# A change to a kernel

A Trainium2 kernel in Tile. Each change is traced through the code before it is run; then its result is given, and at the end why.

## The inputs

From the reference program:

~~~python
D_MODEL = 1024
BATCH = 1
SEQ = 1024
DEPTH = 1
DEC_BATCH = 1
DEC_SEQ = 64
PAST_LEN = 512
CHUNK = 64
N_META = 16
HEAD_DIM = 64
D_ATT = D_MODEL // 2
D_CONV = D_MODEL - D_ATT
N_HEADS = D_ATT // HEAD_DIM
N_KV = 2
GROUP = N_HEADS // N_KV
KV_DIM = N_KV * HEAD_DIM
WINDOW = 128
BAND_CHUNKS = -(-WINDOW // CHUNK) + 1
CONV_W = 31
RMS_EPS = 1e-6
LN_EPS = 1e-5
ATTN_SCALE = HEAD_DIM ** -0.5
SPLIT_IDX = [D_ATT, D_ATT + KV_DIM, D_ATT + 2 * KV_DIM, 2 * D_ATT + 2 * KV_DIM,
             2 * D_ATT + 2 * KV_DIM + 2 * D_CONV]
D_IN = 2 * D_ATT + 2 * KV_DIM + 3 * D_CONV
kernel_name = "hymba_swa_sink_conformer_conv_stream_step"
_drawn_inputs = setup_inputs
def setup_inputs(seed: int = 0) -> dict:
    key = jax.random.key(seed)
    ks = jax.random.split(key, 18)
    rows = min(WINDOW, PAST_LEN)
    f32 = jnp.float32
    nrm = lambda k, shp: jax.random.normal(k, shp, f32)
    return {
        "x_prompt": nrm(ks[0], (BATCH, SEQ, D_MODEL)),
        "x_sample": nrm(ks[1], (DEC_BATCH, DEC_SEQ, D_MODEL)),
        "cache_k": nrm(ks[2], (DEPTH, DEC_BATCH, rows, N_KV, HEAD_DIM)),
        "cache_v": nrm(ks[3], (DEPTH, DEC_BATCH, rows, N_KV, HEAD_DIM)),
        "state_conv": 0.5 * nrm(ks[4], (DEPTH, DEC_BATCH, CONV_W - 1, D_CONV)),
        "meta_tokens": nrm(ks[5], (N_META, D_MODEL)),
        "g_pre": 1.0 + 0.05 * nrm(ks[6], (DEPTH, D_MODEL)),
        "w_in": nrm(ks[7], (DEPTH, D_MODEL, D_IN)) * D_MODEL ** -0.5,
        "sinks": 0.5 * nrm(ks[8], (DEPTH, N_HEADS)),
        "g_att": 1.0 + 0.05 * nrm(ks[9], (DEPTH, D_ATT)),
        "conv_w": nrm(ks[10], (DEPTH, CONV_W, D_CONV)) * CONV_W ** -0.5,
        "ln_g": 1.0 + 0.05 * nrm(ks[11], (DEPTH, D_CONV)),
        "ln_b": 0.02 * nrm(ks[12], (DEPTH, D_CONV)),
        "w_pw": nrm(ks[13], (DEPTH, D_CONV, D_CONV)) * D_CONV ** -0.5,
        "g_conv": 1.0 + 0.05 * nrm(ks[14], (DEPTH, D_CONV)),
        "w_out": nrm(ks[15], (DEPTH, D_ATT + D_CONV, D_MODEL)) * (D_ATT + D_CONV) ** -0.5,
        "g_post": 1.0 + 0.05 * nrm(ks[16], (DEPTH, D_MODEL)),
    }
def setup_inputs(seed=0):
    import zlib
    import numpy as np
    out = dict(_drawn_inputs(seed))
    spreads = {}
    factors = {'sinks': 8.0, 'ln_b': 5.586}
    for name, (base, spread) in spreads.items():
        noise = np.random.default_rng([zlib.crc32(name.encode()), seed]).standard_normal(out[name].shape)
        drawn = base * np.exp(spread * noise) if base else spread * noise
        out[name] = __import__('jax').numpy.asarray(drawn.astype(out[name].dtype))
    for name, factor in factors.items():
        out[name] = (out[name] * factor).astype(out[name].dtype)
    return out
~~~

## The kernel

This version passes the check below. Parts that the changes do not touch are left out, as marked.

~~~python
from contextlib import ExitStack, contextmanager
import numpy as np
import concourse.bass as bass
import concourse.tile as tile
from concourse import mybir
from concourse.masks import make_identity
from concourse._compat import with_exitstack
F32 = mybir.dt.float32
F32R = mybir.dt.float32r
AF = mybir.ActivationFunctionType
ALU = mybir.AluOpType
P = 128
D = 1024
SEQ = 1024
DEC = 64
META = 16
NTOK = SEQ + DEC + META
NQ = SEQ + DEC
KT = D // P
HD = 64
NH = 8
W = 31
LEFT = W - 1
UW = LEFT + SEQ + LEFT + DEC
HW = UW - LEFT
SOFF = SEQ + LEFT
CH = ((0, 384), (384, 768), (768, NTOK))
LNC = ((0, 280), (280, 560), (560, 840), (840, HW))
LNR = ((0, 384), (384, 768), (768, HW))
NCHUNK = SEQ // HD
MB = META + 2
PB = MB + 2 * HD
NKEY = 3 * HD + MB
RMS_EPS = 1e-6
LN_EPS = 1e-5
QT, AT, BT, GAT, GBT = 0, 4, 8, 12, 16
KM, VM = 20, 21
PW = 22
WORDER = [AT, BT, AT + 1, BT + 1, KM, AT + 2, BT + 2, VM, AT + 3, BT + 3] + [
    QT, QT + 1, QT + 2, QT + 3, GBT, GBT + 1, GBT + 2, GAT, GAT + 1, GBT + 3, GAT + 2, GAT + 3, PW, PW + 1]
@with_exitstack
def layer_kernel(ctx: ExitStack, tc: tile.TileContext, x, x_fm, w_in, w_pw, w_out, vec, g_post,
# ... lines 43 to 46 left out
    def prio(p):
        old = tc.cur_priority
        tc.cur_priority = p
        yield
        tc.cur_priority = old
    keep = tc.keep_in_program_order
    pinned = [True]
    class Engine:
        def __init__(self, engine):
            self.engine = engine
        def __getattr__(self, name):
            op = getattr(self.engine, name)
            def call(*a, **k):
                ins = op(*a, **k)
                return keep(ins) if pinned[0] else ins
            return call
    act, dve, pool = Engine(nc.scalar), Engine(nc.vector), Engine(nc.gpsimd)
    def mm(*a, **k):
        return tc.keep_in_program_order(nc.tensor.matmul(*a, **k))
    def tp(*a, **k):
        return tc.keep_in_program_order(nc.tensor.transpose(*a, **k))
    const = ctx.enter_context(tc.tile_pool(name="const", bufs=1))
    bigp = ctx.enter_context(tc.tile_pool(name="bigp", bufs=1))
    wp = ctx.enter_context(tc.tile_pool(name="wp", bufs=2))
    m4 = ctx.enter_context(tc.tile_pool(name="m4", bufs=2))
    sm = ctx.enter_context(tc.tile_pool(name="sm", bufs=2))
    psum = ctx.enter_context(tc.tile_pool(name="psum", bufs=1, space=bass.MemoryType.PSUM))
    def ps_tile(tag, bufs, name):
        return psum.tile([P, 512], F32, tag=tag, bufs=bufs, name=name)
    def chunks(ap):
        return ap.rearrange("p (c q) -> p c q", q=HD)
    def mm_ps(name):
        return ps_tile("mm", 3, name)
    def qtile(name, shape, dt=F32):
        return sm.tile(list(shape), dt, tag="qb", bufs=1, name=name)
    def any_ps(i, name):
        return ps_tile(*(("mm", 3), ("s", 2), ("pt", 2))[i % 3], name)
    def slot(tag, name, shape=(P, 1152), dt=F32):
        return m4.tile(list(shape), dt, tag=tag, bufs=4 if tag == "B" else 2, name=name)
    URG = -100000
    ident = const.tile([P, P], F32, name="ident")
    make_identity(nc, ident)
    ones_m = const.tile([P, P], F32, name="ones_m")
    dve.memset(ones_m, 1.0 / 512.0)
    small = const.tile([P, 21], F32, name="small")
# ... lines 92 to 96 left out
    vt = const.tile([P, 28 + 4 * W], F32, name="vec_t")
    bias = const.tile([P, 2, 4, NKEY], F32, name="bias")
    vE = const.tile([P, P], F32, name="vE")
    vO = const.tile([P, P], F32, name="vO")
    vtok = sm.tile([P, 9, P], F32, tag="vT", bufs=1, name="vtok")
    H = const.tile([P, 4, HW], F32, name="H")
# ... lines 103 to 107 left out
    def conv_w(i, j):
        return vt[:, 28 + i * W + j:29 + i * W + j]
# ... lines 110 to 112 left out
    def load_raw(p, parts=((0, KT),)):
        if p < len(WORDER) and (p not in raws or parts[0][0]):
            m = WORDER[p]
            src = w_in[m] if m < PW else w_pw[m - PW]
            if not parts[0][0]:
                raws[p] = wp.tile([P, KT, P], F32, tag="wraw", bufs=2, name=f"wraw{m}") if p != 2 else None
            for a, b in parts:
                if p == 2:
                    dst = halves[a] = sm.tile([P, 4, P], F32, tag="asq", bufs=2, name=f"wraw{m}_{a}")
                else:
                    dst = raws[p][:, a:b]
                nc.sync.dma_start(dst, src[:, a * P:b * P].rearrange("p (k c) -> p k c", c=P))
    def split_w(p, on_dve=False, dst=None, a=0, b=KT):
        hi_w(p, on_dve, dst, a, b)
        lo_w(p, a, b)
    def hi_w(p, on_dve=False, dst=None, a=0, b=KT):
        m = WORDER[p]
        load_raw(p)
        if not a:
            pre[m] = dst or (wp.tile([P, KT, P], F32R, tag="whi", name=f"whi{m}"),
                             wp.tile([P, KT, P], F32R, tag="wlo", name=f"wlo{m}"))
        raw, hi = halves[a] if p == 2 else raws[p][:, a:b], pre[m][0][:, a:b]
        if on_dve:
            dve.tensor_copy(hi, raw)
        else:
            act.activation(hi, raw, AF.Copy)
    def lo_w(p, a=0, b=KT):
        hi, lo = (t[:, a:b] for t in pre[WORDER[p]])
        raw = halves[a] if p == 2 else raws[p][:, a:b]
        dve.tensor_tensor(out=lo, in0=raw, in1=hi.bitcast(F32), op=ALU.subtract)
    def ahead(mi, n):
        p = WORDER.index(mi)
        if n == 0:
            load_raw(p + 2)
        if n == (0 if AT <= mi < BT else 2 if BT <= mi < GAT else 1):
            split_w(p + 1)
    KG = ((0, 3), (3, 6), (6, KT))
    xT = [bigp.tile([P, KT, 2, b - a], F32R, tag=f"big{n}", name=f"xT{n}") for n, (a, b) in enumerate(CH)]
# ... lines 151 to 155 left out
    xk = sm.tile([P, 1008], F32, tag="kT", bufs=1, name="xk")
    xs = sm.tile([P, 672], F32, tag="sq", bufs=1, name="xs")
    Hflat = H.rearrange("p a b -> p (a b)")
    def width(n):
        return CH[n][1] - CH[n][0]
    def load_x(n, g, parts=None):
        w = width(n)
        a, b = KG[g]
        if (n, g) not in xg:
            t = slot(("T", "P", "B")[g], f"x{n}_{g}") if n < 2 else (xk, vtok.rearrange("p t c -> p (t c)"), xs)[g]
            xg[n, g] = t[:, :(b - a) * w].rearrange("p (k t) -> p k t", t=w)
        o = KT * CH[n][0]
        for c, d in parts or ((a, b),):
            keep(nc.sync.dma_start(xg[n, g][:, c - a:d - a], x_fm[:, o + c * w:o + d * w].rearrange("p (k t) -> p k t", t=w)))
    def x_tiles(n):
        w = width(n)
        return [(j, o, min(P, w - o)) for j, o in enumerate(range(0, w, P))]
    def load_rows(n, *tiles):
        for j in tiles:
            _, o, w = x_tiles(n)[j]
            s = len(rows) % 4
            t = rows[n, j] = Hflat[:w, s * D:(s + 1) * D]
            keep(nc.sync.dma_start(t, x[CH[n][0] + o:CH[n][0] + o + w]))
    def square_rows(n, j):
        if j == 0:
            rx[n] = sm.tile([P, 4], F32, tag="rln", bufs=2, name=f"rx{n}")
            pool.memset(rx[n], 1.0)
        t = rows[n, j]
        w = t.shape[0]
        out = xT[2].rearrange("p k s t -> p (k s t)")[:w, :D]
        act.activation(out, t, AF.Square, accum_out=rx[n][:w, j:j + 1])
    def stat_x(n):
        r = rx[n]
        dve.tensor_scalar(out=r[:, :3], in0=r[:, :3], scalar1=1.0 / D, scalar2=RMS_EPS, op0=ALU.mult, op1=ALU.add)
        pool.tensor_tensor(out=r[:, :3], in0=r[:, :3], in1=mhalf.broadcast_to([P, 3]), op=ALU.pow)
    def split_x(n, k):
        hi_x(n, k)
        lo_x(n, k)
    def hi_x(n, k):
        src = xg[n, k // 3][:, k % 3]
        hi = xT[n][:, k, 0, :]
        act.activation(hi, src, AF.Copy, scale=g_pre[:, k:k + 1])
    def lo_x(n, k):
        src = xg[n, k // 3][:, k % 3]
        hi, lo = xT[n][:, k, 0, :], xT[n][:, k, 1, :]
        dve.scalar_tensor_tensor(out=lo, in0=src, scalar=g_pre[:, k:k + 1], in1=hi.bitcast(F32),
                                 op0=ALU.mult, op1=ALU.subtract)
    def rstd_of(dst, ss, r, n):
        dve.tensor_scalar(out=ss[:r, 0:1], in0=ss[:r, 0:1], scalar1=1.0 / n, scalar2=RMS_EPS,
                                op0=ALU.mult, op1=ALU.add)
        pool.tensor_tensor(out=dst[:r], in0=ss[:r, 0:1], in1=mhalf[:r], op=ALU.pow)
    def renorm(k):
        xf = xg[0, k // 3][:, k % 3]
        dve.scalar_tensor_tensor(out=xf, in0=xf, scalar=g_pre[:, k:k + 1], in1=rbc[0], op0=ALU.mult, op1=ALU.mult)
    def resplit(g):
        a, b = KG[g]
        xf = xg[0, g]
        hi, lo = xT[0][:, a:b, 0, :], xT[0][:, a:b, 1, :]
        act.activation(hi, xf, AF.Copy)
        dve.tensor_tensor(out=lo, in0=xf, in1=hi.bitcast(F32), op=ALU.subtract)
    def diag_x(n):
        r = rx[n]
        diag[n] = sm.tile([P, 384], F32, tag="gate", bufs=7, name=f"xd{n}")
        for j, o, w in x_tiles(n):
            dve.tensor_scalar(out=diag[n][:, o:o + w], in0=ident[:, :w], scalar1=r[:, j:j + 1],
                              scalar2=512.0, op0=ALU.mult, op1=ALU.mult)
    def bcast_x(n):
        w = width(n)
        ps = ps_tile("pt", 2, f"xr{n}")
        mm(ps[:, :w], lhsT=ones_m, rhs=diag[n][:, :w], start=True, stop=True)
        rbc[n] = ps[:, :w]
        if n == 0:
            rbc[n] = sm.tile([P, 384], F32, tag="gate", bufs=7, name="rbc")
            act.activation(rbc[n], ps[:, :w], AF.Copy)
    def scale_x(n, g):
        a, b = KG[g]
        dve.tensor_tensor(out=xg[n, g], in0=xg[n, g],
                          in1=rbc[n].unsqueeze(1).broadcast_to([P, b - a, width(n)]), op=ALU.mult)
    KS = [(k, s) for k in range(KT) for s in range(3)]
    SK = [(k, s) for k in range(KT) for s in range(2)] + [(k, 2) for k in range(KT)]
    HK = [(k, s) for k in range(KT) for s in (0, 2, 1)]
    def unit(mi, n, done, seq=None, ps=None):
        c0, c1 = CH[n]
        if mi not in (KM, VM) and not (AT <= mi < GAT):
            c1 = min(c1, NQ)
        wd = c1 - c0
        box = []
        first = seq is not None
        seq = seq or (KS if n else SK)
        def step(k, s):
            def go():
                if not box:
                    box.append(ps_tile(*ps, f"g{mi}_{n}") if ps else mm_ps(f"g{mi}_{n}"))
                    if not first:
                        ahead(mi, n)
                hi, lo = pre[mi]
                lw, part = ((hi, 0), (hi, 1), (lo, 0))[s]
                mm(box[0][:, :wd], lhsT=lw[:, k, :], rhs=xT[n][:, k, part, :wd],
                   start=((k, s) == seq[0]), stop=((k, s) == seq[-1]))
                if (k, s) == seq[-1]:
                    with prio(URG):
                        done(box[0], n, c0, c1)
            return go
        return [step(k, s) for k, s in seq]
    queue = []
    taps = []
    pace = [9.2, 0]
    def tick():
        if taps:
            pace[1] += 1
            if pace[1] >= pace[0]:
                pace[1] -= pace[0]
                f, j = taps.pop(0)
                f(j)
    def fill(k):
        for _ in range(min(k, len(queue))):
            queue.pop(0)()
            tick()
    def drain():
        fill(len(queue))
    def ucols(c0, c1):
        out = []
        for a, b, off in ((0, SEQ, LEFT), (SEQ, NQ, 2 * LEFT), (NQ, NTOK, LEFT - NTOK)):
            s, e = max(c0, a), min(c1, b)
            if s < e:
                out.append((s, e, s + off))
        return out
    us = {}
    late = []
    def ab_units(i, seqs=(None,) * 3, bps=(("s", 2),) * 3):
        out = []
        pas = {}
        sgs = {}
        def start():
            us[i] = u = slot("B", f"u{i}")
            dve.memset(u[:, 0:LEFT - META], 0.0)
            nc.sync.dma_start(u[:, LEFT + SEQ:LEFT + SEQ + LEFT], stateT[:, i, :])
        def done_a(ps, n, c0, c1):
            if n == 0:
                start()
            pas[n] = ps
            if n in sgs:
                glu(sgs[n], n, c0, c1)
        def done_b(pb, n, c0, c1):
            if n or i > 1:
                sg = new_sg(n)
                act.activation(sg[:, :c1 - c0], pb[:, :c1 - c0], AF.Sigmoid)
                sgs[n] = sg
                if n in pas:
                    glu(sg, n, c0, c1)
                return
            box = []
            def first():
                sg = new_sg(n)
                box.append(sg)
                dve.tensor_tensor(out=sg, in0=pb[:, :384], in1=rbc[0], op=ALU.mult)
                act.activation(sg, sg, AF.Sigmoid)
            def second():
                dve.tensor_tensor(out=box[0], in0=box[0], in1=rbc[0], op=ALU.mult)
                glu(box[0], n, c0, c1)
            late.extend((first, second))
        def new_sg(n):
            return sm.tile([P, 384], F32, tag="gate", bufs=7, name=f"sg{i}_{n}")
        def glu(sg, n, c0, c1):
            u = us[i]
            for s, e, o in ucols(c0, c1):
                dve.tensor_tensor(out=u[:, o:o + e - s], in0=pas[n][:, s - c0:e - c0],
                                        in1=sg[:, s - c0:e - c0], op=ALU.mult)
            if n == 2:
                conv(i)
        for n in range(3):
            out.append((unit(AT + i, n, done_a, seqs[n]), unit(BT + i, n, done_b, seqs[n], bps[n])))
        return out
    def conv_outs(i):
        u = us[i]
        ps = ps_tile("pt", 2, f"uo{i}")
        tp(ps[:LEFT, 0:P], u[:, SEQ:SEQ + LEFT], ident)
        tp(ps[:LEFT, P:2 * P], u[:, UW - LEFT:UW], ident)
        so = sm.tile([P, 2 * P], F32, tag="gate", bufs=7, name=f"uso{i}")
        act.activation(so[:LEFT], ps[:LEFT, :2 * P], AF.Copy)
        nc.sync.dma_start(nc_p[:, i * P:(i + 1) * P], so[:LEFT, 0:P])
        nc.sync.dma_start(nc_s[:, i * P:(i + 1) * P], so[:LEFT, P:2 * P])
    def conv(i):
        u = us[i]
        h = H[:, i, :]
        def tap(j):
            if j == 0:
                keep(dve.tensor_scalar(out=h, in0=u[:, 0:HW], scalar1=conv_w(i, 0), scalar2=None,
                                             op0=ALU.mult))
            else:
                keep(dve.scalar_tensor_tensor(out=h, in0=u[:, j:j + HW], scalar=conv_w(i, j), in1=h,
                                                    op0=ALU.mult, op1=ALU.add))
        taps.extend([(tap, j) for j in range(W)])
    def gtile(name):
        return sm.tile([P, 384], F32, tag="gate", bufs=7, name=name)
    rln = {}
    def ln_pre(n):
        a, b = LNR[n]
        hc = H[:, :, a:b]
        t = sqc[:, a:b]
        dve.tensor_tensor(out=t, in0=hc[:, 0], in1=hc[:, 1], op=ALU.add)
        dve.tensor_tensor(out=t, in0=t, in1=hc[:, 2], op=ALU.add)
        dve.tensor_tensor(out=t, in0=t, in1=hc[:, 3], op=ALU.add)
    def ln_mean(n):
# ... lines 360 to 372 left out
    def ln_tiles(n):
        a, b = LNR[n]
        return [(j, o, min(P, b - a - o)) for j, o in enumerate(range(0, b - a, P))]
    def ln_var(n):
        a, b = LNR[n]
        ps = mm_ps(f"var{n}")
        r = rln[n] = sm.tile([P, 4], F32, tag="rln", bufs=2, name=f"rln{n}")
        dve.memset(r, 1.0)
        for j, o, w in ln_tiles(n):
            mm(ps[:w, 2 * j:2 * j + 2], lhsT=sqc[:, a + o:a + o + w], rhs=ones_m[:, 0:2], start=True, stop=True)
        for j, o, w in ln_tiles(n):
            dve.tensor_scalar(out=r[:w, j:j + 1], in0=ps[:w, 2 * j:2 * j + 1], scalar1=LN_EPS,
                                    scalar2=None, op0=ALU.add)
        nt = len(ln_tiles(n))
        pool.tensor_tensor(out=r[:, :nt], in0=r[:, :nt], in1=mhalf.broadcast_to([P, nt]), op=ALU.pow)
    def ln_diag(n):
        a, b = LNR[n]
        d = sqc[:, a:b]
        for j, o, wt in ln_tiles(n):
            dve.tensor_scalar(out=d[:, o:o + wt], in0=ident[:, :wt], scalar1=rln[n][:, j:j + 1],
                                    scalar2=512.0, op0=ALU.mult, op1=ALU.mult)
    def ln_scale(n):
        a, b = LNR[n]
        w = b - a
        hc = H[:, :, a:b]
        ps = mm_ps(f"rstd{n}")
        mm(ps[:, :w], lhsT=ones_m, rhs=sqc[:, a:b], start=True, stop=True)
        dve.tensor_tensor(out=hc, in0=hc, in1=ps[:, :w].unsqueeze(1).broadcast_to([P, 4, w]),
                                op=ALU.mult)
    def silu(n):
        a, b = LNC[n]
        for i in range(4):
            act.activation(H[:, i, a:b], H[:, i, a:b], AF.Silu, scale=ln_g[:, i:i + 1], bias=ln_b[:, i:i + 1])
    def split_z(n):
        a, b = LNC[n]
        w = b - a
        hc = H[:, :, a:b]
        zh = slot("T", f"zh{n}", (P, 4, 280), F32R)
        zl = slot("P", f"zl{n}", (P, 4, 280), F32R)
        dve.tensor_copy(zh[:, :, :w], hc)
        dve.tensor_tensor(out=zl[:, :, :w], in0=hc, in1=zh[:, :, :w].bitcast(F32), op=ALU.subtract)
        zs[n] = zh, zl
    def pointwise(n, m, wpw):
# ... lines 416 to 418 left out
        hi, lo = wpw[m // 2]
# ... lines 420 to 425 left out
        with prio(URG):
# ... lines 427 to 429 left out
            else:
                t = sm.tile([P, 384], F32, tag="gate", bufs=7, name=f"csq{n}_{m}")
                act.activation(t[:, :w], ps[:, :w], AF.Square)
                pool.tensor_tensor(out=sqc[:, a:b], in0=sqc[:, a:b], in1=t[:, :w], op=ALU.add)
    def row_rstd(src, r, dst, name, ps):
        for o in range(0, P, r):
            mm(ps[o:o + r, 0:2], lhsT=src, rhs=ones_m[:, 0:2], start=True, stop=True)
        r = P
        t = sm.tile([P, 1], F32, tag="rr", bufs=2, name=name + "t")
        dve.tensor_scalar(out=t[:r], in0=ps[:r, 0:1], scalar1=RMS_EPS, scalar2=None,
                                op0=ALU.add)
        pool.tensor_tensor(out=dst[:r], in0=t[:r], in1=mhalf[:r], op=ALU.pow)
# ... lines 442 to 444 left out
    def split_keys():
        kx = sm.tile([P, 2, 4 * PB + NKEY], F32R, tag="sq", bufs=1, name="kx")
        ky = sm.tile([P, 2, 2 * HD + 4 * PB], F32R, tag="kT", bufs=1, name="ky")
        meta = kTb[:, NQ:NTOK]
        half = 4 * 2 * HD
        def pairs(t, a, lo, hi):
            return t[:, a:a + 4 * PB].rearrange("p (b w) -> p b w", w=PB)[:, :, lo:hi]
        for t, o, a, more in ((kx, 0, 0, ((4 * PB, kc), (4 * PB + 2 * HD, meta), (4 * PB + 2 * HD + MB, kTb[:, SEQ:NQ]))),
                              (ky, half, 2 * HD, ((0, kTb[:, half - 2 * HD:half]),))):
            hi, lo = t[:, 0], t[:, 1]
            todo = [(kTb[:, o:o + half].rearrange("p (b w) -> p b w", w=2 * HD),
                     *(pairs(u, a, MB, PB) for u in (hi, lo))),
                    (meta.unsqueeze(1).broadcast_to([P, 4, META]), *(pairs(u, a, 0, META) for u in (hi, lo)))]
            todo += [(src, *(u[:, c:c + src.shape[1]] for u in (hi, lo))) for c, src in more]
            for src, h, l in todo:
                act.activation(h, src, AF.Copy)
                dve.tensor_tensor(out=l, in0=src, in1=h.bitcast(F32), op=ALU.subtract)
            for u in (hi, lo):
                pool.tensor_copy(pairs(u, a, META, MB), zero.unsqueeze(1).broadcast_to([P, 4, 2]))
                if t is kx:
                    c = 4 * PB + 2 * HD + META
                    pool.tensor_copy(u[:, c:c + 2], zero.broadcast_to([P, 2]))
        return kx, ky
    def window(c):
        if c == NCHUNK:
            return kxy[0], 4 * PB, 0
        if c < 2:
            return kxy[0], 0, HD * (2 - c)
        o = PB * ((c - 2) // 2) + HD * (c % 2)
        return (kxy[0], o + MB, 0) if c < 8 else (kxy[1], o - 3 * PB, 0)
    def att_prep(c):
        qs = kqs[c] = sm.tile([P, 2, 4, HD], F32R, tag="qs", bufs=2, name=f"qs{c}")
        act.activation(qs[:, 0], qb[:, c], AF.Copy)
        dve.tensor_tensor(out=qs[:, 1], in0=qb[:, c], in1=qs[:, 0].bitcast(F32), op=ALU.subtract)
    def att_scores(c):
        kt, k0, lo = window(c)
        qs = kqs.pop(c)
        sps = [ps_tile("s", 2, f"s{c}_{g}") for g in range(2)]
        for j in range(2):
            for n, (kp, qp) in enumerate(((0, 0), (0, 1), (1, 0))):
                for g in range(2):
                    gs = slice(g * HD, (g + 1) * HD)
                    mm(sps[g][:, j * 256 + lo:j * 256 + NKEY],
                       lhsT=qs[gs, qp, 2 * j:2 * j + 2, :].rearrange("p t q -> p (t q)"),
                       rhs=kt[gs, kp, k0:k0 + NKEY - lo], start=n == 0, stop=n == 2)
        T = slot("T", f"T{c}", (P, 4, NKEY))
        st = sm.tile([P, 12], F32, tag="st", bufs=2, name=f"st{c}")
        att[c] = lo, T
        for j in range(2):
            for g in range(2):
                i = 2 * g + j
                keep(dve.tensor_tensor_reduce(
                    out=T[:, i, lo:], in0=sps[g][:, j * 256 + lo:j * 256 + NKEY],
                    in1=bias[:, c % 2, i, lo:], scale=-0.125, scalar=3.0e38, op0=ALU.add, op1=ALU.min,
                    accum_out=st[:, i:i + 1]))
        def exps():
            for i in (0, 2, 1, 3):
                act.activation(T[:, i, lo:], T[:, i, lo:], AF.Exp, scale=-1.0,
                               bias=st[:, i:i + 1], accum_out=st[:, 4 + i:5 + i])
        def norm():
            keep(dve.reciprocal(st[:, 8:12], st[:, 4:8]))
            for i in range(4):
                act.activation(T[:, i, lo:], T[:, i, lo:], AF.Copy, scale=st[:, 8 + i:9 + i])
        return exps, norm
    avs = {}
    def att_v(c):
        if c % 2 == 0:
            nc.sync.dma_start(vE[MB:MB + HD], vtok[:HD, c // 2])
            avs[c] = [(NKEY, vE)]
            if c:
                avs[c].insert(0, (2 * HD, vcache if c == NCHUNK else vtok[:, c // 2 - 1]))
        else:
            if c > 1:
                nc.sync.dma_start(vO[:HD], vtok[HD:, c // 2 - 1])
            avs[c] = [(HD + MB, vO if c > 1 else vE), (NKEY, vtok[:, c // 2])]
    def att_transpose(c):
        lo, T = att[c]
        pt = slot("P", f"PT{c}", (P, 2, 512))
        att[c] = []
        for n, (end, v) in enumerate(avs.pop(c)):
            k = end - lo
            ps = ps_tile("pt", 2, f"p{'ab'[n]}{c}")
            for i in range(4):
                tp(ps[:k, i * P:(i + 1) * P], T[:, i, lo:end], ident)
            if n == 0 or c == NCHUNK or c < 8:
                act.activation(pt[:k, n, :], ps[:k, :], AF.Copy)
            else:
                dve.tensor_copy(pt[:k, n, :], ps[:k, :])
            att[c].append((k, v, pt[:, n]))
            lo = end
    def att_values(c):
        sample = c == NCHUNK
        av = ps_tile("av", 1, f"av{c}")
        last = len(att[c]) - 1
        for n, (k, v, pt) in enumerate(att[c]):
            for g in range(2):
                mm(av[g * HD:(g + 1) * HD, :256], lhsT=v[:k, g * HD:(g + 1) * HD],
                   rhs=pt[:k, g * 256:(g + 1) * 256], start=n == 0, stop=n == last)
        av4 = av[:, :256].rearrange("p (t q) -> p t q", t=4)
        act.activation(qb[:, c], av4, AF.Copy)
        Tt = c // 2
        if Tt not in asq:
            asq[Tt] = sm.tile([P, 4, P], F32, tag="asq", bufs=2, name=f"asq{Tt}")
        o = (c % 2) * HD
        act.activation(asq[Tt][:, :, o:o + HD], qb[:, c], AF.Square)
        if c % 2 or sample:
            w = HD if sample else P
            s = asq[Tt]
            pool.tensor_tensor(out=s[:, 0:2, :w], in0=s[:, 0:2, :w], in1=s[:, 2:4, :w], op=ALU.add)
            pool.tensor_tensor(out=s[:, 0, :w], in0=s[:, 0, :w], in1=s[:, 1, :w], op=ALU.add)
    def att_stats(Tt):
        w = HD if Tt == 8 else P
        row_rstd(asq[Tt][:, 0, :w], w, ra[:, Tt:Tt + 1], f"ra{Tt}", mm_ps(f"ra{Tt}"))
    warm_ps = ps_tile("av", 1, "warm_ps")
    for _ in range(11):
        mm(warm_ps[:, :P], lhsT=ident, rhs=ident, start=True, stop=True)
    keep(nc.sync.dma_start(vt, vec))
    h1, h2 = (0, 4), (4, KT)
    load_x(0, 0, [(0, 1)])
    load_raw(0, [h1])
    load_raw(1, [h1])
    load_x(0, 0, [(1, 3)])
    load_x(0, 1, [(3, 5)])
    load_raw(0, [h2])
    load_raw(1, [h2])
    load_x(0, 1, [(5, 6)])
    load_x(0, 2)
    load_raw(2, [h1, h2])
    load_rows(1, 0, 1, 2)
    wq = qtile("wq", (P, 4, KT, P), F32R)
    FIRST = ([(k, s) for k in range(3) for s in range(2)] + [(k, 2) for k in range(3)]
             + [(k, s) for k in range(3, 6) for s in range(2)] + [(3, 2)]
             + [(k, s) for k in range(6, 8) for s in range(2)] + [(k, 2) for k in range(4, 8)])
    (a0, b0), (a1, b1) = ([list(u) for u in zip(*ab_units(0, (FIRST, HK, HK), (("s", 2), ("av", 1), ("s", 2))))],
                          [list(u) for u in zip(*ab_units(1, (HK, HK, HK)))])
    def run(*units, at={}):
        for i, fs in enumerate(zip(*units)):
            for f in at.get(i, ()):
                f()
            for f in fs:
                f()
                tick()
    def call(f, *a, **k):
        return lambda: f(*a, **k)
    def by(u, m):
        return [lambda fs=u[i:i + m]: [f() for f in fs] for i in range(0, len(u), m)]
    S, N, L, H_, L_ = split_x, scale_x, call, hi_x, lo_x
    Q = square_rows
    HW_, LW = hi_w, lo_w
    hi_x(0, 0)
    hi_w(0, b=4)
    hi_w(1, True, b=4)
    lo_x(0, 0)
    run(a0[0], b0[0], at={
        0: [L(S, 0, 1), L(S, 0, 2), L(LW, 0, b=4), L(LW, 1, b=4)],
        6: [L(S, 0, 3), L(S, 0, 4), L(HW_, 0, a=4), L(HW_, 1, True, a=4), L(S, 0, 5)],
        9: [L(S, 0, 6), L(S, 0, 7), L(LW, 0, a=4), L(LW, 1, a=4), L(load_raw, 3, [h1, h2])]
        + [L(load_x, 1, g) for g in range(3)] + [L(load_rows, 0, 0)],
        16: [L(split_w, 2, dst=(wq[:, 0], wq[:, 1]), b=4), L(split_w, 2, a=4)]})
    run(a1[0], at={
        0: [L(Q, 1, 0), L(Q, 1, 1), L(split_w, 3, dst=(wq[:, 2], wq[:, 3]), b=4), L(split_w, 3, a=4), L(Q, 1, 2), L(load_rows, 0, 1, 2)] + [L(load_x, 2, g) for g in range(3)]
        + [L(load_rows, 2, 0)],
        18: [L(stat_x, 1)]})
    run(b1[0], at={
        0: [L(diag_x, 1)],
        12: [L(bcast_x, 1), L(N, 1, 0)] + [L(H_, 1, k) for k in range(3)],
        18: [L(L_, 1, k) for k in range(3)] + [L(Q, 0, 0), L(load_rows, 2, 1), L(N, 1, 1), L(Q, 0, 1), L(load_rows, 2, 2)]})
    load_raw(4)
    load_raw(5)
    run(by(a0[1], 3), by(b0[1], 3), at={
        0: [L(H_, 1, 3), L(H_, 1, 4), L(H_, 1, 5), L(L_, 1, 3), L(L_, 1, 4), L(Q, 0, 2)],
        2: [L(stat_x, 0), L(L_, 1, 5), L(N, 1, 2), L(H_, 1, 6), L(H_, 1, 7)],
        4: [L(L_, 1, 6), L(diag_x, 0), L(L_, 1, 7)],
        6: [L(bcast_x, 0)], 7: [L(lambda: late[0]()), L(lambda: late[2]())]})
    late[1]()
    late[3]()
    run(b1[1], at={2: [L(Q, 2, 0), L(Q, 2, 1), L(Q, 2, 2)], 8: [L(stat_x, 2)]})
    run(a1[1], at={
        0: [L(diag_x, 2)],
        2: [L(bcast_x, 2), L(N, 2, 0)] + [L(H_, 2, k) for k in range(3)],
        4: [L(L_, 2, k) for k in range(3)] + [L(N, 2, 1)],
        8: [L(S, 2, k) for k in range(3, 6)] + [L(N, 2, 2)],
        16: [L(S, 2, k) for k in range(6, 8)]})
    run(by(a0[2], 3), by(b0[2], 3), at={
        0: [L(renorm, k) for k in range(3)], 2: [L(resplit, 0)] + [L(renorm, k) for k in range(3, 6)],
        4: [L(resplit, 1)] + [L(renorm, k) for k in range(6, 8)], 6: [L(resplit, 2)]})
    run(a1[2])
    run(b1[2], at={0: [L(split_w, 4)]})
    qb = qtile("qb", (P, NCHUNK + 1, 4, HD))
    keep(nc.sync.dma_start(bias, bias_in))
    for i, o in enumerate((2 * HD, HD)):
        dve.tensor_scalar(out=bias[:, i, :, o + META:o + META + 1], in0=snk.unsqueeze(2), scalar1=8.0,
                                scalar2=None, op0=ALU.mult)
    pool.memset(vE, 0.0)
    pool.memset(vO, 0.0)
    kc = sm.tile([P, P], F32, tag="asq", bufs=2, name="kc")
    keep(nc.sync.dma_start(kc, cache_kT))
    vcache = sm.tile([P, P], F32, tag="gate", bufs=7, name="vcache")
    keep(nc.sync.dma_start(vcache, cache_v))
    keep(nc.sync.dma_start(nk_s[0:64], cache_k[64:128]))
    keep(nc.sync.dma_start(nv_s[0:64], cache_v[64:128]))
    def add_ab(i):
        pace[0] = 9.4
        for ua, ub in ab_units(i):
            queue.extend(ua + ub)
    def add_kv(mi, dst):
        pace[0] = 9.4
        for n in range(3):
            queue.extend(unit(mi, n, lambda ps, n, c0, c1: act.activation(
                dst[:, c0:c1], ps[:, :c1 - c0], AF.Copy)))
    def add_q(t):
        for n in range(3):
            queue.extend(unit(QT + t, n, lambda ps, n, c0, c1: act.activation(
                qb[:, c0 // HD:c1 // HD, t, :], chunks(ps[:, :c1 - c0]), AF.Copy)))
    gbs = {}
    def add_gb(t):
        def done(ps, n, c0, c1):
            if n == 0:
                gbs[t] = slot("B", f"gb{t}")
                pool.memset(gbs[t][:, SEQ:SOFF], 0.0)
            for s, e, o in ((c0, min(c1, SEQ), c0), (max(c0, SEQ), c1, SOFF)):
                if s < e:
                    act.activation(gbs[t][:, o:o + e - s], ps[:, s - c0:e - c0], AF.Copy)
        for n in range(3):
            queue.extend(unit(GBT + t, n, done))
    gas = []
    dve.tensor_scalar(out=g_ac[:, 0:4], in0=g_ac[:, 0:4], scalar1=0.5, scalar2=None, op0=ALU.mult)
    def gate_att(ready):
        for g in [g for g in gas if all(c in ready for c in range(g[2] // HD, g[3] // HD))]:
            gas.remove(g)
            t, n, c0, c1, gt = g
            dst = qb[:, c0 // HD:c1 // HD, t, :]
            pool.tensor_tensor(out=dst, in0=dst, in1=chunks(gt[:, :c1 - c0]), op=ALU.mult)
    def add_ga(t):
        def done(ps, n, c0, c1):
            gt = sm.tile([P, 384], F32, tag="gate", bufs=7, name=f"ga{t}_{n}")
            gt = gt[:, :c1 - c0]
            act.activation(gt, ps[:, :c1 - c0], AF.Tanh, scale=0.5)
            dve.scalar_tensor_tensor(out=gt, in0=gt, scalar=1.0, in1=ps[:, :c1 - c0], op0=ALU.add, op1=ALU.mult)
            gas.append((t, n, c0, c1, gt))
        for n in range(3):
            queue.extend(unit(GAT + t, n, done))
# ... lines 687 to 696 left out
    add_kv(VM, vfm)
    fill(60)
    conv_outs(2)
    drain()
    add_ab(3)
    fill(24)
    kxy = split_keys()
    for g in range(3):
        ps = ps_tile("pt", 2, f"vt{g}")
        for j in range(3):
            T = 3 * g + j
            r = P if T < 8 else NTOK - 8 * P
            tp(ps[:r, j * P:(j + 1) * P], vfm[:, T * P:T * P + r], ident)
        m = 3 if g < 2 else 2
        act.activation(vtok[:, 3 * g:3 * g + m], ps[:, :m * P].rearrange("p (t c) -> p t c", c=P), AF.Copy)
        if g == 2:
            act.activation(vtok[:r, 8], ps[:r, 2 * P:3 * P], AF.Copy)
    act.activation(vE[:META], vtok[HD:HD + META, 8], AF.Copy)
    act.activation(vO[HD:HD + META], vtok[HD:HD + META, 8], AF.Copy)
    ops_ = ps_tile("pt", 2, "ops")
    tp(ops_[:, 0:P], kTb[:, SEQ - P:SEQ], ident)
    tp(ops_[:HD, P:2 * P], kTb[:, SEQ:NQ], ident)
    so = slot("P", "kvo", (P, 2 * P))
    act.activation(so[:, 0:P], ops_[:, 0:P], AF.Copy)
    act.activation(so[:HD, P:], ops_[:HD, P:2 * P], AF.Copy)
    nc.sync.dma_start(nk_p, so[:, 0:P])
    nc.sync.dma_start(nk_s[64:128], so[:HD, P:])
    nc.sync.dma_start(nv_p, vtok[:, 7])
    nc.sync.dma_start(nv_s[64:128], vtok[:HD, 8])
    drain()
    pace[0] = 9.4
    for t in range(4):
        add_q(t)
    fill(60)
    conv_outs(3)
    drain()
    for add, t in ((add_gb, 0), (add_gb, 1), (add_gb, 2), (add_ga, 0), (add_ga, 1), (add_gb, 3),
                   (add_ga, 2), (add_ga, 3)):
        add(t)
    order = [NCHUNK] + list(range(NCHUNK))
    pace[0] = 10.0
    fill(8)
    att_prep(order[0])
    att_v(order[0])
    fill(16)
    L0, GATE, REST = 11, (9, 11, 12, 14, 16), 72
    for i in range(max(len(order) + 2, L0 + 7)):
        left = len(order) + 1 - i
        quota = (max(24, -(-(len(queue) - REST) // left)) if i else 48) if left > 0 else 26
        n = i - L0
        if i == 2:
            pace[0] = 7.5
        if i < len(order):
            exps, norm = att_scores(order[i])
        if 2 < i <= len(order) + 1:
            att_values(order[i - 2])
        if 1 < i < len(order):
            att_v(order[i])
        if i == len(order) + 1:
            split_w(len(WORDER) - 1, on_dve=True, dst=[sm.tile([P, KT, P], F32R, tag=t, bufs=1, name=f"w1{t}")
                                          for t in ("kT", "vT")])
        if i + 1 < len(order):
            att_prep(order[i + 1])
        fill((32 if i == 1 else 4) if left > 0 else 0)
        if 0 < i <= len(order):
            att_transpose(order[i - 1])
        if i < len(order):
            exps()
        if i in GATE:
            gate_att(order[:i - 1])
        fill(8 if left > 0 else 4)
        if n == 0:
            while taps:
                f, j = taps.pop(0)
                f(j)
            sqc = sm.tile([P, HW], F32, tag="sq", bufs=1, name="sqc")
        for step, at in ((ln_pre, (0,1,3)), (ln_diag, (2, 4, 6))):
            if n in at:
                step(at.index(n))
        if i < len(order):
            norm()
        fill(8 if left > 0 else 4)
        if i == 1:
            att_values(order[0])
# ... lines 781 to 790 left out
    def gb_silu(i):
        act.activation(gbs[i][:, :HW], gbs[i][:, :HW], AF.Silu)
    WO = [4, 5, 6, 7, 0, 1, 2, 3]
# ... lines 794 to 796 left out
    def wo_parts(i):
        if 3 * (i // 3) == i:
            n = min(3, KT - i)
            wo[i] = bigp.tile([P, n, 2, D], F32R, tag=f"big{i // 3}", name=f"wo{i}")
        k = WO[i]
        t = wo[3 * (i // 3)]
        wos[k] = (t[:, i % 3, 0, :], t[:, i % 3, 1, :])
    def wo_load(i):
        m = 2 if i in (2, 5) else 1
        wraws[i] = [wp.tile([P, D], F32, tag="wraw", bufs=2, name=f"woraw{i}") if m == 1 else
                    sm.tile([P, D // 2], F32, tag="qs", bufs=2, name=f"woraw{i}_{h}") for h in range(m)]
        for h, raw in enumerate(wraws[i]):
            nc.sync.dma_start(raw, w_out[WO[i], :, h * D // m:(h + 1) * D // m])
    def wo_hi(i):
        k = WO[i]
        wo_parts(i)
        m = len(wraws[i])
        for h, raw in enumerate(wraws[i]):
            hi = wos[k][0][:, h * D // m:(h + 1) * D // m]
            act.activation(hi, raw, AF.Copy, scale=g_ac[:, k:k + 1])
    def wo_lo(i):
        k = WO[i]
        m = len(wraws[i])
        for h, raw in enumerate(wraws[i]):
            hi, lo = (t[:, h * D // m:(h + 1) * D // m] for t in wos[k])
            dve.scalar_tensor_tensor(out=lo, in0=raw, scalar=g_ac[:, k:k + 1],
                                     in1=hi.bitcast(F32), op0=ALU.mult, op1=ALU.subtract)
        if i + 3 < KT:
            wo_load(i + 3)
# ... lines 826 to 839 left out
    def merge_hi(T):
        mh = wp.tile([P, KT, P], F32R, tag="whi", name=f"mh{T}")
        ml = wp.tile([P, KT, P], F32R, tag="wlo", name=f"ml{T}") if T < 8 else mh[:, :, HD:]
        mrg[T] = mh, ml
        for src, d, dl in merge_views(T):
            act.activation(d, src, AF.Copy)
    def merge_lo(T):
        for src, d, dl in merge_views(T):
            dve.tensor_tensor(out=dl, in0=src, in1=d.bitcast(F32), op=ALU.subtract)
    rcs = set()
    def rc_rstd(T):
        if T in rcs:
            return
        rcs.add(T)
        r = P if T < 8 else HD
        h0 = T * P if T < 8 else SOFF
        row_rstd(sqc[:, h0:h0 + r], r, rc[:, T:T + 1], f"rc{T}", ps_tile("av", 1, f"rc{T}"))
# ... lines 857 to 888 left out
    def parts(T, mh, ml, half):
        steps = ((P, ml, 0), (P, mh, 1), (P, mh, 0)) if T < 8 else ((HD, mh, 1), (P, mh, 0))
        out = [(k, m, lw, wos[k][i]) for k in range(4 * half, 4 * half + 4) for m, lw, i in steps]
        out.insert(0, out.pop(len(steps) - 1))
        return [u + (i == 0, i == len(out) - 1) for i, u in enumerate(out)]
    ny = 0
    for T in (0, 1, 8, 2, 3, 4, 5, 6, 7):
        t0 = T * P
        r = P if T < 8 else HD
        if T not in mrg:
# ... lines 899 to 904 left out
        junk = sm.tile([P, 512], F32, tag="asq", bufs=2, name=f"yj{T}")
        ss = sm.tile([P, 6], F32, tag="yss", bufs=3, name=f"yss{T}")
# ... lines 907 to 935 left out
        dst = y_p[t0:t0 + r] if T < 8 else y_s
# ... lines 937 to 941 left out
_OUTS = [(1024, 1024), (64, 1024), (128, 128), (128, 128), (30, 512),
         (128, 128), (128, 128), (30, 512)]
_SHAPES = [(1, 1024, 1024), (1, 64, 1024), (1, 1, 128, 2, 64), (1, 1, 128, 2, 64),
           (1, 1, 30, 512), (1, 1, 128, 2, 64), (1, 1, 128, 2, 64), (1, 1, 30, 512)]
def _head_cols(base):
    return [np.r_[base + 64 * t:base + 64 * t + 64, base + 64 * (t + 4):base + 64 * (t + 4) + 64]
            for t in range(4)]
def _plain_cols(base, n):
    return [np.arange(base + 128 * i, base + 128 * (i + 1)) for i in range(n)]
# ... lines 951 to 976 left out
    st = f["state_conv"][0, 0].reshape(30, 4, 128).transpose(2, 1, 0)
# ... lines 978 to 983 left out
_IN_NAMES = ["x", "x_fm", "w_in", "w_pw", "w_out", "vec", "g_post", "bias", "cache_kT", "cache_k",
             "cache_v", "stateT"]
def kernel(**inputs):
# ... lines 987 to 990 left out
    for name, a in zip(_IN_NAMES, _layout(inputs)):
        a = np.ascontiguousarray(a)
        arrays[f"in_{name}_dram"] = a
        args.append(nc.dram_tensor(f"in_{name}_dram", a.shape, mybir.dt.from_np(a.dtype),
                                   kind="ExternalInput").ap())
    for i, shape in enumerate(_OUTS):
        args.append(nc.dram_tensor(f"out_{i}_dram", shape, F32, kind="ExternalOutput").ap())
# ... lines 998 to 1002 left out
~~~

## The check

Each version is built for the chip and then run in the instruction-level simulator with its race detector on. The run must end, and the outputs must be finite and agree with the reference within bounds. A version can fail by a data race, a semaphore race, a deadlock, NaN or inf, wrong values, a read of memory that it has not written, or a refusal by the build. The simulator fills memory that was never written with NaN and refuses most reads of bytes that still belong to an earlier tile. Tile gives a tile its slot at its first write; tiles of one tag take their slots in the order in which the code first writes them, while other ready work may be reordered; a deadlock over slots is found when the kernel is built.

## Change 1, to the kernel above

~~~diff
--- before.py
+++ after.py
@@ -51,19 +51,36 @@
         tc.cur_priority = old
     keep = tc.keep_in_program_order
     pinned = [True]
+    given = dict(pe=0.0, dve=0.0, act=0.0)
+    def columns(ap):
+        n = 1
+        for m in ap.shape[1:]:
+            n *= m
+        return n
     class Engine:
-        def __init__(self, engine):
+        def __init__(self, engine, name=None, each=0, column=0):
             self.engine = engine
+            self.name, self.each, self.column = name, each, column
         def __getattr__(self, name):
             op = getattr(self.engine, name)
             def call(*a, **k):
                 ins = op(*a, **k)
+                if self.name:
+                    n = columns(k["out"] if "out" in k else a[0])
+                    given[self.name] = max(given[self.name], given["pe"]) + self.each * (1 + ("accum_out" in k)) + self.column * n
                 return keep(ins) if pinned[0] else ins
             return call
-    act, dve, pool = Engine(nc.scalar), Engine(nc.vector), Engine(nc.gpsimd)
-    def mm(*a, **k):
-        return tc.keep_in_program_order(nc.tensor.matmul(*a, **k))
+    act, dve, pool = Engine(nc.scalar, "act", 200, 0.82), Engine(nc.vector, "dve", 60, 1.18), Engine(nc.gpsimd)
+    def freer():
+        return "dve" if given["dve"] < given["act"] else "act"
+    def mm(out, lhsT, rhs, **k):
+        n = columns(rhs) * (4 if rhs.dtype == F32 else 1) / 2.4
+        if lhsT.shape[0] == HD or out.shape[0] == HD:
+            n /= 2
+        given["pe"] += max(14 + n, 55 if lhsT.shape[0] == HD else 109)
+        return tc.keep_in_program_order(nc.tensor.matmul(out, lhsT=lhsT, rhs=rhs, **k))
     def tp(*a, **k):
+        given["pe"] += 109
         return tc.keep_in_program_order(nc.tensor.transpose(*a, **k))
     const = ctx.enter_context(tc.tile_pool(name="const", bufs=1))
     bigp = ctx.enter_context(tc.tile_pool(name="bigp", bufs=1))
@@ -257,16 +274,15 @@
                         done(box[0], n, c0, c1)
             return go
         return [step(k, s) for k, s in seq]
+    FIRST = [(0, 0), (0, 1), (1, 0), (1, 1), (0, 2), (1, 2)] + [(k, s) for k in range(2, KT) for s in (0, 2, 1)]
+    SECOND = [(k, s) for m in (0, 4) for s in (0, 1, 2) for k in range(m, m + 4)]
     queue = []
     taps = []
-    pace = [9.2, 0]
+    AHEAD = 600
     def tick():
-        if taps:
-            pace[1] += 1
-            if pace[1] >= pace[0]:
-                pace[1] -= pace[0]
-                f, j = taps.pop(0)
-                f(j)
+        while taps and given["dve"] < given["pe"] + AHEAD:
+            f, j = taps.pop(0)
+            f(j)
     def fill(k):
         for _ in range(min(k, len(queue))):
             queue.pop(0)()
@@ -324,7 +340,7 @@
             if n == 2:
                 conv(i)
         for n in range(3):
-            out.append((unit(AT + i, n, done_a, seqs[n]), unit(BT + i, n, done_b, seqs[n], bps[n])))
+            out.append((unit(AT + i, n, done_a, seqs[n]), unit(BT + i, n, done_b, SECOND if seqs[n] is FIRST else seqs[n], bps[n])))
         return out
     def conv_outs(i):
         u = us[i]
@@ -480,6 +496,7 @@
         kt, k0, lo = window(c)
         qs = kqs.pop(c)
         sps = [ps_tile("s", 2, f"s{c}_{g}") for g in range(2)]
+        given["pe"] += 500
         for j in range(2):
             for n, (kp, qp) in enumerate(((0, 0), (0, 1), (1, 0))):
                 for g in range(2):
@@ -504,7 +521,11 @@
         def norm():
             keep(dve.reciprocal(st[:, 8:12], st[:, 4:8]))
             for i in range(4):
-                act.activation(T[:, i, lo:], T[:, i, lo:], AF.Copy, scale=st[:, 8 + i:9 + i])
+                if freer() == "act":
+                    act.activation(T[:, i, lo:], T[:, i, lo:], AF.Copy, scale=st[:, 8 + i:9 + i])
+                else:
+                    dve.tensor_scalar(out=T[:, i, lo:], in0=T[:, i, lo:], scalar1=st[:, 8 + i:9 + i],
+                                      scalar2=None, op0=ALU.mult)
         return exps, norm
     avs = {}
     def att_v(c):
@@ -526,7 +547,7 @@
             ps = ps_tile("pt", 2, f"p{'ab'[n]}{c}")
             for i in range(4):
                 tp(ps[:k, i * P:(i + 1) * P], T[:, i, lo:end], ident)
-            if n == 0 or c == NCHUNK or c < 8:
+            if freer() == "act":
                 act.activation(pt[:k, n, :], ps[:k, :], AF.Copy)
             else:
                 dve.tensor_copy(pt[:k, n, :], ps[:k, :])
@@ -562,19 +583,15 @@
     h1, h2 = (0, 4), (4, KT)
     load_x(0, 0, [(0, 1)])
     load_raw(0, [h1])
-    load_raw(1, [h1])
     load_x(0, 0, [(1, 3)])
     load_x(0, 1, [(3, 5)])
     load_raw(0, [h2])
-    load_raw(1, [h2])
     load_x(0, 1, [(5, 6)])
     load_x(0, 2)
+    load_raw(1, [h1, h2])
     load_raw(2, [h1, h2])
     load_rows(1, 0, 1, 2)
     wq = qtile("wq", (P, 4, KT, P), F32R)
-    FIRST = ([(k, s) for k in range(3) for s in range(2)] + [(k, 2) for k in range(3)]
-             + [(k, s) for k in range(3, 6) for s in range(2)] + [(3, 2)]
-             + [(k, s) for k in range(6, 8) for s in range(2)] + [(k, 2) for k in range(4, 8)])
     (a0, b0), (a1, b1) = ([list(u) for u in zip(*ab_units(0, (FIRST, HK, HK), (("s", 2), ("av", 1), ("s", 2))))],
                           [list(u) for u in zip(*ab_units(1, (HK, HK, HK)))])
     def run(*units, at={}):
@@ -590,46 +607,48 @@
         return [lambda fs=u[i:i + m]: [f() for f in fs] for i in range(0, len(u), m)]
     S, N, L, H_, L_ = split_x, scale_x, call, hi_x, lo_x
     Q = square_rows
-    HW_, LW = hi_w, lo_w
+    HW_, LW, R = hi_w, lo_w, renorm
     hi_x(0, 0)
     hi_w(0, b=4)
-    hi_w(1, True, b=4)
     lo_x(0, 0)
-    run(a0[0], b0[0], at={
-        0: [L(S, 0, 1), L(S, 0, 2), L(LW, 0, b=4), L(LW, 1, b=4)],
-        6: [L(S, 0, 3), L(S, 0, 4), L(HW_, 0, a=4), L(HW_, 1, True, a=4), L(S, 0, 5)],
-        9: [L(S, 0, 6), L(S, 0, 7), L(LW, 0, a=4), L(LW, 1, a=4), L(load_raw, 3, [h1, h2])]
+    hi_x(0, 1)
+    lo_x(0, 1)
+    lo_w(0, b=4)
+    run(a0[0], at={
+        2: [L(S, 0, 2), L(S, 0, 3), L(S, 0, 4)],
+        6: [L(HW_, 0, a=4), L(LW, 0, a=4), L(S, 0, 5), L(S, 0, 6), L(S, 0, 7)],
+        12: [L(HW_, 1, b=4), L(LW, 1, b=4), L(HW_, 1, a=4), L(LW, 1, a=4)]})
+    run(b0[0], at={
+        0: [L(split_w, 2, dst=(wq[:, 0], wq[:, 1]), b=4), L(split_w, 2, a=4), L(load_raw, 3, [h1, h2])]
         + [L(load_x, 1, g) for g in range(3)] + [L(load_rows, 0, 0)],
-        16: [L(split_w, 2, dst=(wq[:, 0], wq[:, 1]), b=4), L(split_w, 2, a=4)]})
+        12: [L(Q, 1, 0), L(Q, 1, 1)]})
     run(a1[0], at={
-        0: [L(Q, 1, 0), L(Q, 1, 1), L(split_w, 3, dst=(wq[:, 2], wq[:, 3]), b=4), L(split_w, 3, a=4), L(Q, 1, 2), L(load_rows, 0, 1, 2)] + [L(load_x, 2, g) for g in range(3)]
-        + [L(load_rows, 2, 0)],
-        18: [L(stat_x, 1)]})
+        0: [L(Q, 1, 2), L(load_rows, 0, 1, 2)] + [L(load_x, 2, g) for g in range(3)] + [L(load_rows, 2, 0)],
+        6: [L(split_w, 3, dst=(wq[:, 2], wq[:, 3]), b=4), L(split_w, 3, a=4), L(stat_x, 1)]})
     run(b1[0], at={
         0: [L(diag_x, 1)],
-        12: [L(bcast_x, 1), L(N, 1, 0)] + [L(H_, 1, k) for k in range(3)],
-        18: [L(L_, 1, k) for k in range(3)] + [L(Q, 0, 0), L(load_rows, 2, 1), L(N, 1, 1), L(Q, 0, 1), L(load_rows, 2, 2)]})
+        6: [L(bcast_x, 1), L(N, 1, 0)] + [L(H_, 1, k) for k in range(3)],
+        18: [L(L_, 1, k) for k in range(3)] + [L(Q, 0, 0), L(load_rows, 2, 1), L(N, 1, 1)]})
     load_raw(4)
     load_raw(5)
     run(by(a0[1], 3), by(b0[1], 3), at={
-        0: [L(H_, 1, 3), L(H_, 1, 4), L(H_, 1, 5), L(L_, 1, 3), L(L_, 1, 4), L(Q, 0, 2)],
-        2: [L(stat_x, 0), L(L_, 1, 5), L(N, 1, 2), L(H_, 1, 6), L(H_, 1, 7)],
+        0: [L(H_, 1, 3), L(H_, 1, 4), L(H_, 1, 5), L(L_, 1, 3), L(L_, 1, 4), L(Q, 0, 1), L(load_rows, 2, 2), L(Q, 0, 2)],
+        2: [L(L_, 1, 5), L(stat_x, 0), L(N, 1, 2), L(H_, 1, 6), L(H_, 1, 7)],
         4: [L(L_, 1, 6), L(diag_x, 0), L(L_, 1, 7)],
-        6: [L(bcast_x, 0)], 7: [L(lambda: late[0]()), L(lambda: late[2]())]})
+        6: [L(bcast_x, 0), L(Q, 2, 0)], 7: [L(lambda: late[0]()), L(lambda: late[2]())]})
     late[1]()
     late[3]()
-    run(b1[1], at={2: [L(Q, 2, 0), L(Q, 2, 1), L(Q, 2, 2)], 8: [L(stat_x, 2)]})
+    run(b1[1], at={0: [L(Q, 2, 1), L(Q, 2, 2)], 4: [L(R, 0), L(R, 1), L(stat_x, 2)], 8: [L(R, 2), L(R, 3)],
+                   16: [L(diag_x, 2), L(R, 4), L(R, 5)]})
     run(a1[1], at={
-        0: [L(diag_x, 2)],
         2: [L(bcast_x, 2), L(N, 2, 0)] + [L(H_, 2, k) for k in range(3)],
         4: [L(L_, 2, k) for k in range(3)] + [L(N, 2, 1)],
         8: [L(S, 2, k) for k in range(3, 6)] + [L(N, 2, 2)],
         16: [L(S, 2, k) for k in range(6, 8)]})
     run(by(a0[2], 3), by(b0[2], 3), at={
-        0: [L(renorm, k) for k in range(3)], 2: [L(resplit, 0)] + [L(renorm, k) for k in range(3, 6)],
-        4: [L(resplit, 1)] + [L(renorm, k) for k in range(6, 8)], 6: [L(resplit, 2)]})
-    run(a1[2])
-    run(b1[2], at={0: [L(split_w, 4)]})
+        0: [L(R, 6), L(R, 7)] + [L(resplit, g) for g in range(3)]})
+    run(a1[2], at={0: [L(split_w, 4)]})
+    run(b1[2])
     qb = qtile("qb", (P, NCHUNK + 1, 4, HD))
     keep(nc.sync.dma_start(bias, bias_in))
     for i, o in enumerate((2 * HD, HD)):
@@ -644,11 +663,9 @@
     keep(nc.sync.dma_start(nk_s[0:64], cache_k[64:128]))
     keep(nc.sync.dma_start(nv_s[0:64], cache_v[64:128]))
     def add_ab(i):
-        pace[0] = 9.4
         for ua, ub in ab_units(i):
             queue.extend(ua + ub)
     def add_kv(mi, dst):
-        pace[0] = 9.4
         for n in range(3):
             queue.extend(unit(mi, n, lambda ps, n, c0, c1: act.activation(
                 dst[:, c0:c1], ps[:, :c1 - c0], AF.Copy)))
@@ -724,7 +741,6 @@
     nc.sync.dma_start(nv_p, vtok[:, 7])
     nc.sync.dma_start(nv_s[64:128], vtok[:HD, 8])
     drain()
-    pace[0] = 9.4
     for t in range(4):
         add_q(t)
     fill(60)
@@ -734,18 +750,19 @@
                    (add_ga, 2), (add_ga, 3)):
         add(t)
     order = [NCHUNK] + list(range(NCHUNK))
-    pace[0] = 10.0
     fill(8)
     att_prep(order[0])
     att_v(order[0])
-    fill(16)
-    L0, GATE, REST = 11, (9, 11, 12, 14, 16), 72
-    for i in range(max(len(order) + 2, L0 + 7)):
+    fill(124)
+    L0, GATE, REST = 99, (9, 11, 12, 14, 16), 72
+    i = -1
+    while (i := i + 1) < max(len(order) + 2, L0 + 7 if L0 < 99 else 0):
         left = len(order) + 1 - i
-        quota = (max(24, -(-(len(queue) - REST) // left)) if i else 48) if left > 0 else 26
+        print("it",i,len(taps),len(queue),{k:int(v) for k,v in given.items()},L0)
+        if L0 == 99 and i >= 9 and (i == 12 or len(taps) < 2):
+            L0 = i
+        quota = (max(20, -(-(len(queue) - REST) // left)) if i else 40) if left > 0 else 26
         n = i - L0
-        if i == 2:
-            pace[0] = 7.5
         if i < len(order):
             exps, norm = att_scores(order[i])
         if 2 < i <= len(order) + 1:
~~~

### Trace

**Step 1. The hunks in order.**
- `Engine`, `mm` and `tp` keep a build-time clock, `given`. `freer()` chooses ACT or DVE from it.
- `FIRST` is redefined and `SECOND` is new. `tick` now emits conv taps while `given["dve"] < given["pe"] + 600`.
- `ab_units` pairs `SECOND` with `FIRST`.
- `att_scores` adds 500 to the clock. `norm` and the `pt` copy choose their engine with `freer()`.
- Prologue: loads, splits, squares, renorm and resplit move (tags wraw, whi, asq, rln, gate; `Hflat`; `xT`).
- The `pace` resets go. `fill(16)` becomes `fill(124)`. `L0` is chosen at run time (9 to 12), and the quota minimum drops from 24 to 20.

**Step 2. New wrapper code.** `columns` takes `k["out"]` or `a[0]`, and every printed call has one of them. `mm` receives `lhsT` and `rhs` by keyword in all printed calls. `FIRST` has 6 + 6·3 = 24 entries and `SECOND` has 2·3·4 = 24, each (k, s) once, so start and stop each fire once. `seqs[n] is FIRST` is False for `None`. Nothing breaks here.

**Step 3. Are operands of `a0[0]` written before use?** Entries 0–5 use k = 0, 1, and `hi_x(0,1)`, `lo_x(0,1)`, `lo_w(0, b=4)` precede them. k=2 starts at entry 6, after the entry 2 splits. k=4 starts at entry 12, after `HW_ 0 a=4` at 6. `b0[0]` starts after `HW_/LW 1` at 12. `load_raw(1, [h1, h2])` allocates once and loads both halves. Closed.

**Step 4. `Hflat` row slots.** The index is `len(rows) % 4`: (1,0..2) take 0, 1, 2; (0,0) takes 3; (0,1),(0,2) take 0, 1; (2,0) takes 2; (2,1) takes 3; (2,2) takes 0. Q(1,0) and Q(1,1) run in `b0[0]` before their slots are reloaded. Q(1,2) precedes `load_rows(2, 0)`, Q(0,0) precedes (2,1), and Q(0,1) precedes (2,2). No row is overwritten before its square.

**Step 5. Statistics and renorm.** `stat_x(0)` follows Q(0,2). `stat_x(2)` follows Q(2,2), and `diag_x(2)` follows it. The junk writes into `xT[2]` end before `H_ 2`. `R` covers k = 0..7 once, after `rbc[0]` exists, and the last unnormalised use of `xT[0]` is `b1[0]`, before `resplit`. The values match the old ones.

**Step 6. PSUM and weight slots.** The "s" order is b0_0, b1_0, b1_1; the third waits for `late[0]`, emitted earlier. "mm" slot 0 returns with `late[1]`. `split_w(4)` takes the whi slot of `pre[AT]`, whose last matmul is in `a0[2]`, before `a1[2]`. Closed.

**Step 7. Engine choice.** `tensor_scalar` with a `[P,1]` fp32 scalar on SBUF is legal. A DVE copy from PSUM to fp32 SBUF is legal by the Trainium skill's PSUM page. Both are tracked tiles. Closed.

**Step 8. Tag "B", four slots.** First writes run x0_2, x1_2, u0, u1, u2, u3, gb0, gb1, gb2, gb3. Hence gb_i needs the slot of u_i, free only after its 31 taps: 31, 62, 93 and 124 taps in total. `keep` pins DVE and ACT order. If gb_i's evacuation is emitted while taps of u_i remain, ACT stops there; a later DVE op that needs a later ACT result then stands before those taps. Formerly the tap rate was tied to pops (one per 7.5 to 10). Is the bound still held?

**Step 9. Clock figures.** One tap is 60 + 1.18·1118 = 1379 ns. A 384-column matmul is 174 ns. From the end of `a0[2]`/`b0[2]` to the first chunk of gb2 (pop 168), PE time is about 7.4 + 12 + 24 + 12 + 24 + 47.5 + 1.6 + 28 + 1.2 = 158 µs. Other DVE work is about 26 µs (13 `lo_w` at 1268 ns, glu, keys, scores), and DVE starts perhaps 2 µs ahead. The taps come to roughly 95, against 93 needed. gb0 and gb1 are safe. gb2 holds by a small margin.

**Step 10. gb3.** The queue starts at 576, and gb3's first `done` is at pop 5·72 + 24 = 384. Pops are 8 + 124 = 132, then 40 at i=0 (the tail fill is left out; the quota is taken), giving 172. At i=1, 32 + 8 + 8 = 48 gives 220. From i=2, (356 − 72)/16 is under 20, so the quota is 20. After i=9 the count is 380, and `fill(4)` at i=10 reaches 384.

The flush of all taps stands under `n == 0`. `L0` is set from i=9 only if `len(taps) < 2`, otherwise at i=12. The old version reached pop 384 around i=12, after its flush at i=11.

**Step 11. Taps by i=10.** An attention iteration advances PE by about 20·165 ns + 3.0 µs = 6.3 µs. DVE otherwise spends 4·368 + 362 + 65 ns, about 0.35 µs of `lo_w` and 0.4 µs of gate work. ACT carries about 7 µs if it takes all copies, so `freer()` moves roughly 0.6 µs to DVE. About 2.2 taps remain per iteration. i=1 adds about 5.5 and i=2..9 about 18, so roughly 118 of 124 are out when gb3's evacuation is emitted. More than one remaining means no early flush.

**Step 12. Does that close a cycle?** At i=10, `done` for gb3 issues `pool.memset(gbs[t]...)` and an ACT copy; both wait for u3's last tap. After them on ACT comes `exps()`. `norm()` puts `dve.reciprocal(st[:, 8:12], st[:, 4:8])` on DVE, which needs `exps`. Taps emitted after it wait behind it, so a cycle forms if any tap is left past `norm()`. The estimate leaves about six, with an error of several taps either way.

**Step 13. Other places.** `sqc` at i=9 reuses the "sq" slot of kx, last read for c=7 at i=8. Gate tiles stay at most seven, with `GATE` unchanged. Some uses of n between the fills are left out.

**Step 14. Forecast.** Prologue data flow holds. The one exposed place is the slot order between u3's taps and gb3, no longer bounded by pops. A build-time deadlock over tag "B" is the likeliest failure. If the tap count is somewhat higher than estimated, the flush at i=9 or 10 closes it and the kernel passes.

Verdict before the run: it deadlocks (chance of passing: 46 in 100).

### Result

The version deadlocked.

~~~text
DeadlockException: Deadlock detected!
Tile wraw22_2927 (needed by I-2928, InstDMACopy from kernel.py::141) is waiting for a slot of tag 'wraw' of pool 'wp' (bufs=2); all of that tag's slots are held by wraw14_2319, wraw15_2625.
Tile gb3_2716 (needed by I-2718, InstActivation from kernel.py::67) is waiting for a slot of tag 'B' of pool 'm4' (bufs=4); all of that tag's slots are held by gb0_1679, gb1_1774, gb2_1900, u3_1063.
If the tiles on a line above must be live at the same time, raise bufs= for their tag or give some of them another tag.
  line 1015, in kernel: with tile.TileContext(nc) as tc:
~~~

## Trying a fix

Steps 8, 10 and 12 found this: gb3_2716 waits on tag B for the slot of u3_1063; wraw22_2927 sits behind it. A repair must emit u_t's taps before gb_t's first write, so add_gb's done bounds all four.

~~~diff
--- before.py
+++ after.py
@@ -678,4 +678,7 @@
         def done(ps, n, c0, c1):
             if n == 0:
+                while len(taps) > W * (3 - t):
+                    f, j = taps.pop(0)
+                    f(j)
                 gbs[t] = slot("B", f"gb{t}")
                 pool.memset(gbs[t][:, SEQ:SOFF], 0.0)
~~~

All four convolutions are queued before gb0, so leaving at most 31·(3 − t) taps means u_t has none left when gb_t is written; DVE then needs nothing that stands behind that ACT copy. Emission depends no longer on the clock estimate. L0 should become 11 where taps remain at i=10, as in the passing kernel. The remaining risk is a second slot cycle in the left-out tail, where pops now run earlier. Chance of passing: 82 in 100.

The patched version passed the check.

The pass confirms that bounding the taps before each `gb` tile's first write cures the fault. It gives up some spreading of taps, since any above the bound come in one burst. Three claims are wrong: "Emission depends no longer on the clock estimate" (below the bound `tick` still uses it), "DVE then needs nothing that stands behind that ACT copy" (a later `lo_w` does, harmlessly), and "A repair must emit u_t's taps before gb_t's first write" (it is enough to emit them before the next DVE work that needs a result from behind that ACT copy). `L0` was not shown, and the patched version was not run on a chip.

## Why change 1 failed

By the check's text a tile takes its slot at its first write, so a slot's last readers must not stand, in their engine's pinned order, behind work that waits, directly or through another engine, for the new tile. Here `u3` still has taps left when `gb3` is first written at pop 384, and pop 385 closes the cycle: its `split_w` puts `hi_w` behind the blocked ACT copy and `lo_w` before the remaining taps on DVE. The message agrees: the `wraw14` that it lists as held is the tile that this `split_w` reads. Before the change, the flush at i=11 preceded pop 384, if the left-out tail fill adds no pops beyond the quota.

On a chip. The build stops while the instructions are being ordered, so no program exists and nothing reaches a chip.

The trace in hindsight. The verdict before the run was right. Steps 8 and 10 decided it. Step 1 is false in "`L0` is chosen at run time": the loop is Python, and `L0` is chosen while the kernel is built. Step 8 is false in placing `x1_2` before `u0`: after the change `u0` is first written by the `memset` at the end of `a0[0]`, and `load_x(1, 2)` follows in `b0[0]`. Its conclusion that `gb3` needs the slot of `u3` stands, as the message shows. Step 12 is true in "a cycle forms if any tap is left past `norm()`", but it misses the earlier point, the `lo_w` of pop 385. Step 14 is false in "the flush at i=9 or 10 closes it": by step 10's count, the flush at i=10 follows pop 385, so only i=9 would close it. Steps 9 and 11 are clock estimates, and the number of taps left is not printed. The failing run settles that `gb2` did get its slot. Step 10 took 40 pops at i=0 from the printed quota, but the tail fill that would pop them is among the left-out lines. Step 6 checked early weight slots but not the later `wraw` chain. The patched version needs neither the clock nor the pop count for this order.

To carry over. When a change decouples the emission of a tile's last readers from the work that reuses its slot, check that no pinned work emitted ahead of those readers on their engine waits, directly or through another engine, for the tile that reuses the slot.
